# A change to a kernel

A Trainium2 kernel in raw Bass. Each change is traced through the code before it is run; then its result is given, and at the end why.

## The inputs

From the reference program:

~~~python
D_MODEL = 1024
BATCH = 1
SEQ = 512
DEPTH = 1
HEAD_DIM = 64
N_DIFF_HEADS = 4
DIFF_V_DIM = 2 * HEAD_DIM
N_SB_HEADS = 8
DIFF_QK_WIDTH = N_DIFF_HEADS * 2 * HEAD_DIM
DIFF_V_WIDTH = N_DIFF_HEADS * DIFF_V_DIM
SB_WIDTH = N_SB_HEADS * HEAD_DIM
MIX_WIDTH = DIFF_V_WIDTH + SB_WIDTH
QKV_WIDTH = 2 * DIFF_QK_WIDTH + DIFF_V_WIDTH + 3 * SB_WIDTH
QKV_SPLITS = (DIFF_QK_WIDTH, 2 * DIFF_QK_WIDTH, 2 * DIFF_QK_WIDTH + DIFF_V_WIDTH,
              2 * DIFF_QK_WIDTH + DIFF_V_WIDTH + SB_WIDTH,
              2 * DIFF_QK_WIDTH + DIFF_V_WIDTH + 2 * SB_WIDTH)
D_FF = 2816
CONV_WIDTH = 3
N_BUCKETS = 32
MAX_DISTANCE = 128
Q_BLOCK = 128
RMS_EPS = 1e-6
MIX_WIDTH_2 = D_MODEL
NSA_HEADS = MIX_WIDTH_2 // 2 // HEAD_DIM
NSA_KV_HEADS = 2
SWA_HEADS = MIX_WIDTH_2 // 2 // HEAD_DIM
SWA_KV_HEADS = 2
CMP_BLOCK = 32
CMP_STRIDE = 16
CMP_HIDDEN = 256
SEL_BLOCK = 64
SEL_TOPK = 16
SEL_Q_CHUNK = 64
NSA_WINDOW = 512
SWA_WINDOW = 128
BAND_BLOCK = 128
N_NSA_BRANCHES = 3
def setup_inputs(seed=0):
    out = dict(first_inputs(seed))
    for name, value in second_inputs(seed + 1).items():
        if name != "x":
            out[name + "_2"] = value
    return out
def setup_inputs(seed=0):
    import zlib
    import numpy as np
    out = dict(_drawn_inputs(seed))
    spreads = {}
    factors = {'lambda_q1': 3.721,
     'lambda_k1': 2.7,
     'lambda_q2': 64.0,
     'conv_b': 6.533,
     'cmp_k_pos_2': 27.021,
     'cmp_k_b1_2': 64.0,
     'cmp_v_b1_2': 21.551,
     'swa_sinks_2': 6.992}
    for name, (base, spread) in spreads.items():
        noise = np.random.default_rng([zlib.crc32(name.encode()), seed]).standard_normal(out[name].shape)
        drawn = base * np.exp(spread * noise) if base else spread * noise
        out[name] = jnp.asarray(drawn.astype(out[name].dtype))
    for name, factor in factors.items():
        out[name] = (out[name] * factor).astype(out[name].dtype)
    return out
~~~

## The kernel

This version passes the check below. Parts that the changes do not touch are left out, as marked.

~~~python
from contextlib import ExitStack
import math
import numpy as np
import concourse.bass as bass
from concourse import mybir
F32 = mybir.dt.float32
F32R = mybir.dt.float32r
I32 = mybir.dt.int32
ALU = mybir.AluOpType
ACT = mybir.ActivationFunctionType
AX_X = mybir.AxisListType.X
P = 128
# ... lines 13 to 15 left out
KC = D // P
HD = 64
FF = 2816
FC = FF // P
UNIT = 1024
RING = 6
AHEAD = RING - 1
DEEP = 4
EPS = 1e-6
LAM_INIT = 0.8 - 0.6 * math.exp(-0.3 * 0)
SCALE = HD ** -0.5
# ... lines 27 to 30 left out
CMP_BLOCK, CMP_STRIDE, CMP_HID = 32, 16, 256
NCMP = (T - CMP_BLOCK) // CMP_STRIDE + 1
# ... lines 33 to 50 left out
_at = 0
for _name, _n in (("attn_pre", KC), ("attn_post", KC), ("ffn_pre", KC), ("ffn_post", KC),
                  ("ffn1", KC), ("mix", KC), ("ffn2", KC), ("final", KC),
                  ("conv_w", 3 * 2 * FC), ("conv_b", 2 * FC), ("pos_k", 16), ("pos_v", 16),
                  ("b1_k", 2), ("b1_v", 2), ("w2_k", 2 * HD), ("w2_v", 2 * HD)):
    PARAMS[_name] = (_at, _n)
    _at += _n
N_PARAMS = _at
ROW_LAM, ROW_SUB, ROW_SBN, ROW_SINK = 0, 4 * HD, 4 * HD + 2 * HD, 4 * HD + 3 * HD
N_ROW = ROW_SINK + N_SWA
FIRST_ORDER = [6, 7, 2, 3, 4, 5, 0, 1]
LAST_ORDER = [[6, 0, 1, 2, 3, 4, 5, 7], list(range(KC)), list(range(KC))]
MOVED = (6, 0, 1, 2, 3)
WO_ORDER = [6, 0, 1, 2, 3, 4, 5, 7]
EARLY = 5
WO_NEXT = {1: (1,), 3: (2,), 4: (3,), 5: (4,), 6: (5, 6)}
GROUPS1 = [(kind, c) for c in range(4) for kind in ("sb", "diff")]
def unit_order():
    order = list(range(20, 24))
    for g, (kind, c) in enumerate(GROUPS1):
        p = 2 * c + (kind == "sb")
        order += [2 * p, 2 * p + 1]
        if g == 1:
            order += list(range(16, 20))
    order += [24 + j for j in WO_ORDER] + list(range(U_UP1, U_MIX))
    order += [U_MIX + MIX_AT[name] for name in MIX_FIRST]
    order += list(range(U_MIX + 13, U_MIX + 17))
    order += [U_MIX + (17 + CMP_AT[name] if name in CMP_AT else MIX_AT[name]) for name in FILL2_TASKS]
    return order + [U_WO2 + j for j in WO_ORDER] + list(range(U_UP3, N_UNITS))
MIX_AT = {n: i for i, n in enumerate(("q0", "q1", "q2", "q3", "ks", "kw", "kc", "vc",
                                      "qb0", "qb1", "qb2", "qb3", "kb"))}
CMP_AT = {f"{n}{t}": 4 * s + t for s, n in enumerate(("cmp_k", "cmp_v")) for t in range(4)}
MIX_FIRST = ["ks", "kw", "q0", "q1"]
FILL2_TASKS = (["kc", "vc", "q2"] + [f"cmp_k{t}" for t in range(4)] + ["q3"]
               + [f"cmp_v{t}" for t in range(4)] + ["kb", "qb0", "qb1", "qb2", "qb3"])
ORDER = unit_order()
def fill2_unit(name):
    return U_FILL2 + FILL2_TASKS.index(name)
def chunk_unit(ci):
    return (4 if ci < 4 else 8) + ci
CHUNK_BANK = [4, 5, 7, 6] + [7 - ci % 2 for ci in range(4, 16)]
EVAC2 = [n for n in MIX_FIRST + FILL2_TASKS if n in MIX_AT]
# ... lines 93 to 102 stand in the diff
        total += sum(f) if isinstance(f, tuple) else f
        if total >= count:
            return n
    raise AssertionError(count)
FILL1 = ([7] * 8 + [8] * 4) * 2 + [7] * 8 + [8] + [6] * 8
FILL1 = FILL1 + [(0, 4)] * 2 + [(3, 4)] * 4 + [(3, 0), (3, 12), (12, 6), 6]
def turn_steps(g):
    return 4 * (g + 1) + 3 * max(0, g - 1)
NEXT_LATE = {14: 46, 15: 49}
def bucket_runs():
    exact = N_BUCKETS // 2
    runs = [(b, b, b) for b in range(exact)]
    d = np.arange(exact, T)
    large = exact + (np.log(d.astype(np.float32) / exact) / math.log(MAX_DISTANCE / exact)
                     * (N_BUCKETS - exact)).astype(np.int32)
    large = np.minimum(large, N_BUCKETS - 1)
    for b in range(exact, N_BUCKETS):
        at = d[large == b]
        if len(at):
            runs.append((b, int(at[0]), int(at[-1])))
    return runs
def build(nc, weights, x_t, params, rows, table_t, bias_line, out_t):
    with ExitStack() as top:
        def sem(name):
            return top.enter_context(nc.semaphore(name))
        def sb(name, shape, dtype=F32, ctx=top):
            return ctx.enter_context(nc.sbuf_tensor(name, shape, dtype))
        row = sb("row", [P, N_ROW])
# ... lines 131 to 140 stand in the diff
        ident = sb("ident", [P, P])
        stat = sb("stat", [P, 4, 8])
        small = sb("small", [P, 64])
        tab = sb("tab", [N_DIFF, N_BUCKETS])
        gates = sb("gates", [P, TB, 3 * N_NSA])
        sb("gap1", [P, 8])
        sq = sb("sq", [P, 2, T])
        rstd = sb("rstd", [P, T])
        tmp = sb("tmp", [P, 2, T])
        with ExitStack() as scope:
            Y2 = sb("Y2", [P, KC, T], ctx=scope)
        H_hi = sb("H_hi", [P, KC, T], F32R)
        H_lo = sb("H_lo", [P, KC, T], F32R)
        with ExitStack() as scope:
            A = sb("A", [P, FC, T], ctx=scope)
            A_hi = sb("A_hi", [P, DEEP, T], F32R, scope)
            A_lo = sb("A_lo", [P, DEEP, T], F32R, scope)
            conv = sb("conv", [P, 2, 2, T], ctx=scope)
        with ExitStack() as scope:
            with ExitStack() as inner:
                kp_hi_flat = sb("kp_hi", [P, 2 * T], F32R, inner)
                kp_lo_flat = sb("kp_lo", [P, 2 * T], F32R, inner)
            L1 = sb("L1", [P, 2, T], ctx=scope)
            scratch = sb("scratch", [P, 2 * T], ctx=scope)
            with ExitStack() as inner:
                C = sb("C", [P, 8, T], ctx=inner)
            with ExitStack() as inner:
                K_f = sb("K_f", [P, 2, T], ctx=inner)
                QF = sb("QF", [P, 6, T], ctx=inner)
                B_f = sb("B_f", [P, T], ctx=inner)
                QB = sb("QB", [P, 4, T], ctx=inner)
            with ExitStack() as inner:
                T_hi = sb("T_hi", [P, KC, T], F32R, inner)
            QK = sb("QK", [P, 16, T], ctx=scope)
            V = sb("V", [P, 2, TB, T], ctx=scope)
            O = sb("O", [P, TB, D], ctx=scope)
            with ExitStack() as inner:
                T_lo = sb("T_lo", [P, KC, T], F32R, inner)
            strip = sb("strip", [P, 8, T], ctx=scope)
            L0 = sb("L0", [P, 2, T], ctx=scope)
            ident_r = sb("ident_r", [P, P], F32R, scope)
            mask_r = sb("mask_r", [P, P], F32R, scope)
            cdist = sb("cdist", [P, P], ctx=scope)
            kc2 = sb("kc2", [P, 64], ctx=scope)
            hid = sb("hid", [P, 2, 2, 2 * NCMP], ctx=scope)
        W, WT = sq, tmp
        line = O[0:N_DIFF, 0, 0:LINE]
        kpair = V[:, 1, 0:2, :]
        def as_windows(t):
            return t[:, 0:16 * 2 * NCMP].rearrange("p (j n) -> p j n", j=16)
        kp_hi, kp_lo = as_windows(kp_hi_flat), as_windows(kp_lo_flat)
        kp = as_windows(scratch)
# ... lines 193 to 199 stand in the diff
        vc4 = QF[:, 0, :]
        def cmp_L(g):
            return L1[:, g, :]
        def cmp_PT(h):
            return scratch[:, bass.ts(h, P)]
        def swa_strip(h):
            home = V[:, 1, h // 2, :]
            return home[:, (h % 2) * 256:(h % 2 + 1) * 256]
        PS = top.enter_context(nc.psum_tensor("PS", [P, 8, T], F32))
        def pc(name, k, n=1):
            a, _ = PARAMS[name]
            return par[:, a + k:a + k + n]
        loaded = [sem(f"loaded{i}") for i in range(RING)]
        hi_done = sem("hi_done")
        lo_done = sem("lo_done")
        unit_done = sem("unit_done")
        x_loaded = [sem(f"x_loaded{i}") for i in range(4)]
        x0_loaded, w0_loaded, w0_hi, w0_lo, gain_loaded = map(sem, ("x0_loaded", "w0_loaded", "w0_hi", "w0_lo", "gain_loaded"))
        par_loaded, row_loaded, tab_loaded = map(sem, ("par_loaded", "row_loaded", "tab_loaded"))
        const_done = sem("const_done")
        dve_self = sem("dve_self")
        act_self = sem("act_self")
        line_out = sem("line_out")
        out_done = sem("out_done")
        block = top.enter_context(nc.Block())
        y_done = [sem(f"y_done{i}") for i in range(3)]
        unit_end = {}
        _ended = 0
        for _u in range(N_UNITS):
            _last = [(U_DN1, 0), (U_DN2, 1), (U_DN3, 2)]
            _of = [i for d, i in _last if d + FC - 2 <= _u < d + FC]
            if _of:
                unit_end[_u] = (y_done[_of[0]], KC)
            else:
                _ended += 1
                unit_end[_u] = (unit_done, _ended)
        def wait_unit(eng, u):
            done, count = unit_end[u]
            eng.wait_ge(done, count)
        norm_summed = sem("norm_summed")
        norm_log = sem("norm_log")
        norm_inverse = sem("norm_inverse")
# ... lines 242 to 275 left out
        STAT = 6
# ... lines 277 to 286 left out
        def pe_stat(pe, n):
            pe.wait_ge(n.added, n.adds)
            mm = pe.matmul(PS[:, STAT, :], ones[:, :], n.total, start=True, stop=n.fold)
            if not n.fold:
                pe.wait_ge(n.squared, KC)
                mm = pe.matmul(PS[:, STAT, :], ones[:, :], sq[:, (KC - 1) % 2, :], start=False, stop=True)
            mm.then_inc(norm_summed, 1)
# ... lines 294 to 301 left out
        def act_fold(act, n, k):
            n.wait_ready(act, k)
            c = n.order[k]
            act.activation(H_hi[:, c, :], X[:, c, :], ACT.Copy, scale=pc(n.name, c)).then_inc(n.hi, 1)
# ... lines 306 to 315 left out
        def dve_norm(dve, n, wait=True):
# ... lines 317 to 320 left out
        def pe_first(pe, n, u0, units, late=0):
            for part in ([range(units - late), range(units - late, units)] if late else [range(units)]):
                pe.wait_ge(lo_done, u0 + part[-1] + 1)
                for k in range(KC):
                    pe.wait_ge(n.hi, k + 1)
                    c = n.order[k]
                    for j in part:
                        for w in (w_hi, w_lo):
                            pe.matmul(PS[:, j, :], w[:, (u0 + j) % RING, bass.ts(c, P)], H_hi[:, c, :],
                                      start=(k == 0 and w is w_hi), stop=False)
            for j in range(units):
                for k in range(KC):
# ... lines 333 to 335 left out
                    m = pe.matmul(PS[:, j, :], w_hi[:, (u0 + j) % RING, bass.ts(c, P)], H_lo[:, c, :],
# ... lines 337 to 347 left out
        def split_matmul(pe, out, w_slot, w_cols, h_hi, h_lo, first, last, skip=False):
            a, b = w_hi[:, w_slot, w_cols], w_lo[:, w_slot, w_cols]
# ... lines 350 to 352 left out
        def pe_chunk(pe, slot, bank, hi=H_hi, lo=H_lo):
            for k in range(KC):
                m = split_matmul(pe, PS[:, bank, :], slot, bass.ts(k, P), hi[:, k, :], lo[:, k, :],
                                 k == 0, k == KC - 1)
            m.then_inc(unit_done, 1)
        def pe_token_unit(pe, u, t, banks, width, free=None):
            for tb in range(TB):
                for kk in range(2):
                    k = 2 * t + kk
                    wh = w_hi[:, u % RING, kk * T:kk * T + width]
                    wl = w_lo[:, u % RING, kk * T:kk * T + width]
                    hh, hl = H_hi[:, k, bass.ts(tb, P)], H_lo[:, k, bass.ts(tb, P)]
# ... lines 365 to 371 left out
        def act_hi(act, u):
            if u < N_UNITS:
                slot = u % RING
                act.wait_ge(loaded[slot], 16 * (u // RING + 1))
                act.activation(w_hi[:, slot, :], stage[:, slot, :], ACT.Copy).then_inc(hi_done, 1)
        def act_next(act, u):
            act_hi(act, u + AHEAD)
        def pool_lo(pool, u):
            slot = u % RING
            pool.wait_ge(hi_done, u + 1)
            for half in range(2):
                cols = bass.ts(half, T)
                lo = pool.tensor_tensor(w_lo[:, slot, cols], stage[:, slot, cols], w_hi[:, slot, cols].bitcast(F32),
# ... lines 385 to 396 left out
        def pe_ffn(pe, inst, u_up, u_dn, norm):
# ... lines 398 to 400 left out
            for u in range(4, 2 * FC):
# ... lines 402 to 404 left out
                pe_chunk(pe, (u_up + u) % RING, pair_bank(u // 2) + u % 2)
            for f in range(FC - 2):
                pe.wait_ge(lo_done, u_dn + f + 1)
                pe.wait_ge(a_lo_done, inst * FC + f + 1)
                slot = (u_dn + f) % RING
                for at, m in enumerate(FIRST_ORDER if f == 0 else range(KC)):
                    if f == 0 and at in (2, 4, 6):
                        pe.wait_ge(zs, z0 + 2 * FC - 6 + at)
                    mm = split_matmul(pe, PS[:, m, :], slot, bass.ts(m, P), A_hi[:, f % DEEP, :], A_lo[:, f % DEEP, :],
                                      f == 0, False)
                mm.then_inc(unit_done, 1)
            pe.wait_ge(lo_done, u_dn + FC)
            for m in LAST_ORDER[inst]:
                for f in (FC - 2, FC - 1):
                    if m == LAST_ORDER[inst][0]:
                        pe.wait_ge(a_lo_done, inst * FC + f + 1)
                    mm = split_matmul(pe, PS[:, m, :], (u_dn + f) % RING, bass.ts(m, P), A_hi[:, f % DEEP, :],
                                      A_lo[:, f % DEEP, :], False, f == FC - 1)
                mm.then_inc(y_done[inst], 1)
        def act_ffn(act, inst, u_up, u_dn, convolved):
            g0 = inst * FC
            def split(f):
# ... lines 427 to 429 left out
                act.activation(A_hi[:, f % DEEP, :], A[:, f, :], ACT.Copy).then_inc(a_hi_done, 1)
# ... lines 431 to 522 left out
        def half_map(q, k, m, i, k0, nk):
            rows = slice(m * HD, (m + 1) * HD)
            return q[rows, bass.ts(i, P)], k[rows, k0:k0 + nk]
# ... lines 526 to 531 left out
        for p, (kind, c) in enumerate(GROUPS1):
            q, k = chunk1(2 * p), chunk1(2 * p + 1)
            groups1.append(len(items1))
            for i in reversed(range(TB)) if p == 7 else range(TB):
                k0, nk, s0 = full(i)
                if kind == "diff":
                    item(items1, kind="diff", i=i, keys=(k0, nk), group=p,
                         maps=[half_map(q, k, m, i, k0, nk) for m in range(2)],
                         bias=strip[:, c, s0:s0 + nk],
                         v=[V[:, 0, kb, bass.ts(c, P)] for kb in range(nk // P)],
                         out=O[:, i, bass.ts(c, P)])
                else:
                    for m in range(2):
                        h = 2 * c + m
                        item(items1, kind="sb", i=i, keys=(k0, nk), group=p,
                             maps=[half_map(q, k, m, i, k0, nk)],
                             v=[V[:, 1, kb, bass.ts(h, HD)] for kb in range(nk // P)],
                             out=O[:, i, T + h * HD:T + (h + 1) * HD])
        for p in range(8):
            c, q = p % 4, queries2(p)
            groups2.append(len(items2))
            for i in range(TB):
                if p < 4:
                    k0, nk, s0 = full(i)
                    for branch in range(2):
                        k = HOME2[("ks", "kw")[branch]]
                        for g in range(2):
                            h = 4 * g + c
                            item(items2, kind="soft", i=i, keys=(k0, nk), group=p,
# ... lines 561 to 563 left out
                                 out=O[:, i, bass.ts(h, HD)], add=(branch == 1),
# ... lines 565 to 601 left out
        at2 = Attn("at2", items2, groups2, SCALE)
        qk_evac = [sem("qk_evac1"), sem("qk_evac2")]
        T_PS, PV_PS = 3, 5
        cm = {k: sem("cm_" + k) for k in (
            "raw", "kp", "kp_hi", "kp_lo", "mlp", "pre_t", "hid", "kv", "kv_sb", "none", "blank", "z", "zz", "s", "l", "e", "p", "t", "pt", "pv", "used")}
        def wait_evac(eng, a, group):
            if a is at1:
                eng.wait_ge(qk_evac[0], 2 * group + 2)
            else:
                names = [f"q{group}" if group < 4 else f"qb{group - 4}"]
                names += ["ks", "kw"] if group < 4 else ["kb"]
                eng.wait_ge(qk_evac[1], 1 + max(EVAC2.index(name) for name in names))
        def hook(a, engine, step, what):
            a.hooks[engine].setdefault(step, []).append(what)
# ... lines 616 to 627 left out
        def dve_evac2(dve, name):
            u = fill2_unit(name) if name in FILL2_TASKS else U_MIX + MIX_FIRST.index(name)
            wait_unit(dve, u)
            dve.tensor_tensor(HOME2[name], PS[:, BANK2.get(name, 6), :], rstd[:, :], ALU.mult).then_inc(qk_evac[1], 1)
        for e, name in enumerate(FILL2_TASKS):
            at = filled(FILL2, fill2_steps(name)) + 1
            hook(at2, "act", at + 1, lambda act, u=U_FILL2 + e: act_next(act, u))
            hook(at2, "pool", at + 1, lambda pool, u=U_FILL2 + e: pool_lo(pool, u + AHEAD))
            if name in MIX_AT:
                hook(at2, "dve0", at, lambda dve, name=name: dve_evac2(dve, name))
        hook(at1, "pe0", 2, lambda pe: pe.wait_ge(v_ready[0], 2 * TB))
        hook(at1, "dve0", groups1[1], lambda dve: dve.wait_ge(strips_done[0], 17))
        hook(at2, "pe0", 2, lambda pe: pe.wait_ge(v_ready[1], TB))
        v_ready = [sem("v_ready1"), sem("v_ready2")]
        def pe_attn(pe, a, fill=None, per_item=()):
# ... lines 643 to 646 left out
            for n in range(len(items) + 3):
# ... lines 648 to 654 left out
                if it is not None and (it.kind == "diff" or n % 2 == 0):
                    pair = [it] if it.kind == "diff" else [it, items[n + 1]]
                    maps = [(x, m) for x in pair for m in range(len(x.maps))]
                    if it.map0 >= 2:
                        pe.wait_ge(a.s_read, it.map0 - 1)
                    for cols in pieces(it.nk):
                        last = cols.stop == it.nk
                        for x, m in maps:
                            q, k = x.maps[m]
                            mm = pe.matmul(PS[:, x.bank[m], cols], q, k[:, cols], start=True,
                                           stop=(not last or x.kind != "sb"))
                            if last and (x.kind == "soft" or m == 1):
                                mm.then_inc(a.qk_done, 1)
# ... lines 668 to 672 left out
                if 2 <= n < len(items) + 2:
# ... lines 674 to 677 left out
                    for kb in range(it.nk // P):
                        mm = pe.transpose(PS[:, T_PS + it.n % 2, bass.ts(kb, P)], W[:, it.n % 2, bass.ts(kb, P)], ident[:, :])
                    mm.then_inc(a.turned, 1)
                run_fill(late)
                if n >= 3:
# ... lines 683 to 686 left out
                    for kb in range(it.nk // P):
                        mm = pe.matmul(PS[:, PV_PS, 0:it.dv], WT[:, it.n % 2, bass.ts(kb, P)], it.v[kb],
                                       start=(kb == 0), stop=(kb == it.nk // P - 1))
                    mm.then_inc(a.pv_done, 1)
                for what in a.hooks["pe"].get(n, []):
                    what(pe)
        def act_attn(act, a, link, after):
            items = a.items
            for n in range(len(items) + 2):
# ... lines 696 to 728 left out
                if n >= 2:
# ... lines 730 to 733 left out
                    act.activation(WT[:, it.n % 2, 0:it.nk], PS[:, T_PS + it.n % 2, 0:it.nk], ACT.Copy).then_inc(a.wt_ready, 1)
# ... lines 735 to 807 left out
        def pe_turn1(pe, b, g):
# ... lines 809 to 813 left out
            else:
                pe.wait_ge(at2.o_done, groups2[6] if g < 6 else len(items2))
# ... lines 816 to 819 left out
            for i in range(TB):
                mm = pe.transpose(PS[:, bank, bass.ts(i, P)], O[:, i, bass.ts(k, P)], ident[:, :])
                if i == TB - 1:
                    mm.then_inc(o_turned[b], 1)
                yield
# ... lines 825 to 827 left out
        def act_turn1(act, b, g):
            act.wait_ge(o_turned[b], g + 1)
            act.activation(turned(b, g)[0], PS[:, 7, :], ACT.Copy).then_inc(o_hi[b], 1)
# ... lines 831 to 834 left out
        def pe_wo1(pe, b, at, groups):
            u, j = (U_WO, U_WO2)[b] + at, WO_ORDER[at]
            for g in groups:
                hi, lo = turned(b, g)
                pe.wait_ge(o_split[b], g + 1)
                cols = bass.ts(TURN_ORDER[b][g], P)
                for x, (w, h) in enumerate(((w_hi, hi), (w_hi, lo), (w_lo, hi))):
                    mm = pe.matmul(PS[:, j, :], w[:, u % RING, cols], h, start=(g == 0 and x == 0),
                                   stop=(g == 7 and x == 2))
                    if g == 7 and x == 2:
                        mm.then_inc(unit_done, 1)
                    yield
        def pe_chunk_steps(pe, u, bank):
            pe.wait_ge(lo_done, u + 1)
            for k in range(KC):
                for x, (w, h) in enumerate(((w_hi, H_hi), (w_hi, H_lo), (w_lo, H_hi))):
                    mm = pe.matmul(PS[:, bank, :], w[:, u % RING, bass.ts(k, P)], h[:, k, :],
                                   start=(k == 0 and x == 0), stop=(k == KC - 1 and x == 2))
                    if k == KC - 1 and x == 2:
                        mm.then_inc(unit_done, 1)
                    yield
        def pe_wo_early(pe, b, a):
            yield from pe_turn1(pe, b, 0)
            for g in range(1, 6):
                yield from pe_turn1(pe, b, g)
                if g == 1:
                    pe.wait_ge(lo_done, (U_WO, U_WO2)[b] + 1)
                    pe.wait_ge(qk_evac[b], 16 if b == 0 else len(EVAC2))
                yield from pe_wo1(pe, b, 0, [g - 1])
            yield from pe_wo1(pe, b, 0, [5])
            pe.wait_ge(a.s_read, sum(len(it.maps) for it in a.items))
            for at in range(1, 3):
                pe.wait_ge(lo_done, (U_WO, U_WO2)[b] + at + 1)
                yield from pe_wo1(pe, b, at, range(6))
        def pe_fill1(pe):
            for ci in range(4, 16):
                pe.wait_ge(qk_evac[0], ci - 1)
                yield from pe_chunk_steps(pe, chunk_unit(ci), CHUNK_BANK[ci])
            yield from pe_wo_early(pe, 0, at1)
        def pe_mlp(pe, name):
            s, t = name[4] == "v", int(name[5])
            u = fill2_unit(name)
            if t == 0:
                pe.wait_ge(cm["kp_lo"], s + 1)
                if s == 1:
                    pe.wait_ge(cm["mlp"], 1)
# ... lines 881 to 894 stand in the diff
        def pe_fill2(pe):
            for name in FILL2_TASKS:
                if name in CMP_AT:
                    yield from pe_mlp(pe, name)
                    continue
                if name == "kc":
                    pe.wait_ge(rcol_done, 2)
                elif name == "vc":
                    pe.wait_ge(v_ready[1], TB)
                else:
                    pe.wait_ge(qk_evac[1], EVAC2.index({"q2": "kc"}.get(name, EVAC2[EVAC2.index(name) - 1])) + 1)
                yield from pe_chunk_steps(pe, fill2_unit(name), BANK2.get(name, 6))
            yield from pe_wo_early(pe, 1, at2)
        def pe_wo_rest(pe, b, a):
            def run(steps):
                for _ in steps:
                    pass
            for at in range(3, EARLY):
                pe.wait_ge(lo_done, (U_WO, U_WO2)[b] + at + 1)
                if WO_ORDER[at] == 3:
                    pe.wait_ge(a.wt_ready, len(a.items) - 1)
                run(pe_wo1(pe, b, at, range(6)))
                run(pe_turn1(pe, b, at + 3))
            for g in (6, 7):
                for at in range(EARLY):
                    run(pe_wo1(pe, b, at, [g]))
            for at in range(EARLY, KC):
                pe.wait_ge(lo_done, (U_WO, U_WO2)[b] + at + 1)
                if at == EARLY:
                    pe.wait_ge(a.wt_ready, len(a.items))
                    pe.wait_ge(a.o_done, len(a.items))
                run(pe_wo1(pe, b, at, range(8)))
        head_sq = sem("head_sq")
        head_sum = sem("head_sum")
        head_ln = sem("head_ln")
        head_root = sem("head_root")
        head_mul = sem("head_mul")
        gain_ready = sem("gain_ready")
        def head_group(p):
            heads = 1 if GROUPS1[p][0] == "diff" else 2
            k = TURN_ORDER[0][p]
            cols = O[:, :, bass.ts(k, P)]
            done = groups1[p + 1] if p < 7 else len(items1)
            return cols, heads, done
        def pool_head_square(p):
            def what(pool):
                cols, _, done = head_group(p)
                pool.wait_ge(at1.o_done, done)
                z = scratch[:, 0:T].rearrange("p (i d) -> p i d", i=TB)
                pool.tensor_tensor(z, cols, cols, ALU.mult).then_inc(head_sq, 1)
            return what
        def pool_head_scale(p):
            def what(pool):
                cols, heads, _ = head_group(p)
                pool.wait_ge(head_root, p + 1)
                if heads == 1:
                    x = cols
# ... lines 952 to 958 left out
                else:
                    x = cols.rearrange("p i (h d) -> p i h d", h=2)
# ... lines 961 to 997 left out
            at = filled(FILL1, 24 * 12 + turn_steps(g)) + 1
            hook(at1, "act0", at, lambda act, g=g: act_turn1(act, 0, g))
            hook(at1, "dve0", at, lambda dve, g=g: dve_turn1(dve, 0, g))
        rcol_turned = sem("rcol_turned")
        rcol_done = sem("rcol_done")
        def pe_rcol(pe, n):
            pe.wait_ge(norm_inverse, n.at)
            for tb in range(TB):
                mm = pe.transpose(PS[:, STAT, bass.ts(tb, P)], rstd[:, bass.ts(tb, P)], ident[:, :])
            mm.then_inc(rcol_turned, 1)
        def dve_rcol(dve, b):
            dve.wait_ge(rcol_turned, b + 1)
            dve.tensor_copy(rcol[:, :], PS[:, STAT, :].rearrange("p (b c) -> p b c", b=TB)[:, :, 0]).then_inc(rcol_done, 1)
        swa_done = sem("swa_done")
        gate_e = sem("gate_e")
        def dve_gates(dve):
            dve.wait_ge(gate_e, 1)
            dve.tensor_scalar(gates[:, :, :], gates[:, :, :], 1.0, None, ALU.add).then_inc(gate_e, 1)
            dve.wait_ge(gate_e, 2)
            dve.reciprocal(gates[:, :, :], gates[:, :, :]).then_inc(gate_e, 1)
            dve.wait_ge(gate_e, 3)
        hook(at2, "dve0", 1, dve_gates)
        lam_e = sem("lam_e")
        def pool_windows(s):
            def what(pool):
                pool.wait_ge(cm["raw"], 64 * (s + 1))
                if s == 1:
                    wait_unit(pool, fill2_unit("cmp_k3"))
                win = bass.AP(tensor=kpair.tensor, offset=kpair.offset,
                              ap=[kpair.ap[0], [2, 16], [T, 2], [CMP_STRIDE, NCMP]])
                pos = pc("pos_k" if s == 0 else "pos_v", 0, 16).unsqueeze(2).unsqueeze(3).to_broadcast([P, 16, 2, NCMP])
                pool.tensor_tensor(kp.rearrange("p j (g c) -> p j g c", g=2), win, pos, ALU.add).then_inc(cm["kp"], 1)
            return what
        def act_windows(s):
            def what(act):
                act.wait_ge(cm["kp"], s + 1)
                act.activation(kp_hi, kp, ACT.Copy).then_inc(cm["kp_hi"], 1)
            return what
        def pool_windows_lo(s):
            def what(pool):
                pool.wait_ge(cm["kp_hi"], s + 1)
                pool.tensor_tensor(kp_lo, kp, kp_hi.bitcast(F32), ALU.subtract).then_inc(cm["kp_lo"], 1)
# ... lines 1040 to 1056 stand in the diff
            for s in range(2):
                for half in range(2):
                    at = s * CMP_HID + half * P
                    act.activation(hid[:, s, half, :], PS[:, 7, at:at + 2 * NCMP], ACT.Gelu_apprx_tanh,
                                   bias=pc("b1_k" if s == 0 else "b1_v", half)).then_inc(cm["hid"], 1)
            act.preload_act_table_set("natural_log_exp_and_others")
        def pe_second(pe):
            pe.wait_ge(cm["hid"], 4)
            for g in range(2):
                for half in range(2):
                    pe.matmul(PS[g * HD:(g + 1) * HD, 7, P:P + NCMP], pc("w2_k", half * HD, HD),
                              hid[:, 0, half, g * NCMP:(g + 1) * NCMP], start=(half == 0), stop=(half == 1))
            for i in range(4):
                for g in range(2):
                    for half in range(2):
                        mm = pe.matmul(PS[32 * i:32 * i + NCMP, 7, g * HD:(g + 1) * HD],
                                       hid[:, 1, half, g * NCMP:(g + 1) * NCMP], pc("w2_v", half * HD, HD),
                                       start=(half == 0), stop=(half == 1))
            mm.then_inc(cm["kv"], 1)
        def dve_blank_values(dve):
            dve.memset(kc2[:, :], 0.0).then_inc(cm["none"], 1)
            dve.wait_ge(cm["pre_t"], 1)
            dve.memset(vc4, 0.0).then_inc(cm["none"], 1)
        def act_second(act):
            act.wait_ge(cm["kv"], 1)
            act.wait_ge(cm["none"], 2)
            for g in range(2):
                rows = slice(g * HD, (g + 1) * HD)
                act.activation(kc2[rows, g * 32:g * 32 + NCMP], PS[rows, 7, P:P + NCMP], ACT.Copy).then_inc(cm["kv_sb"], 1)
            for i in range(4):
                rows = slice(32 * i, 32 * i + NCMP)
                act.activation(vc4.rearrange("p (g i d) -> p g i d", g=2, i=TB)[rows, :, i, :],
                               PS[rows, 7, 0:2 * HD].rearrange("p (g d) -> p g d", g=2), ACT.Copy).then_inc(cm["kv_sb"], 1)
        def pe_cmp_s(half):
            def what(pe):
                pe.wait_ge(cm["kv_sb"], 6)
                if half == 1:
                    pe.wait_ge(cm["z"], 4)
                for r in (2 * half, 2 * half + 1):
                    for i in range(TB):
                        mm = pe.matmul(PS[:, 7, bass.ts(4 * (r % 2) + i, 64)], QF[:, 2 + r, bass.ts(i, P)], kc2[:, :],
                                       start=True, stop=True)
                mm.then_inc(cm["s"], 1)
            return what
        def cmp_logits(g):
            return cmp_L(g).rearrange("p (h c) -> p h c", c=32)[:, :, 0:NCMP]
# ... lines 1103 to 1107 left out
        def dve_cmp_logits(half):
            def what(dve):
                dve.wait_ge(cm["s"], half + 1)
# ... lines 1111 to 1113 left out
                for g in range(2):
                    z = cmp_L(g).rearrange("p (h i c) -> p h i c", h=4, i=4)
                    for r in (2 * half, 2 * half + 1):
                        dve.scalar_tensor_tensor(out=z[:, r, :, 0:NCMP], in0=dist[:, :, 0:NCMP], scalar=slope(4 * g + r),
                                                 in1=zs[:, r % 2, :, g, 0:NCMP], op0=ALU.mult, op1=ALU.add).then_inc(cm["z"], 1)
            return what
        def dve_cmp_shift(g):
            def what(dve):
# ... lines 1122 to 1129 left out
                dve.tensor_tensor(cmp_logits(g), cmp_logits(g), mx.unsqueeze(2).to_broadcast([P, 16, NCMP]),
# ... lines 1131 to 1153 left out
        def dve_cmp_weigh(g):
            def what(dve):
                mx = small[:, 32:48]
                dve.wait_ge(cm["zz"], 4 * g + 4)
                dve.tensor_tensor(cmp_logits(g), cmp_logits(g), mx.unsqueeze(2).to_broadcast([P, 16, NCMP]),
                                  ALU.mult).then_inc(cm["p"], 1)
            return what
        def pe_cmp_turn(g):
            def what(pe):
# ... lines 1163 to 1166 left out
                for r in range(4):
                    mm = pe.transpose(PS[:, 7, bass.ts(r, P)], cmp_L(g)[:, bass.ts(r, P)], ident[:, :])
                mm.then_inc(cm["t"], 1)
            return what
        def act_cmp_turn(g):
            def what(act):
                act.wait_ge(cm["t"], g + 1)
                act.activation(scratch[:, bass.ts(g, T)], PS[:, 7, :], ACT.Copy).then_inc(cm["pt"], 1)
            return what
        def pe_cmp_pv(pair):
            def what(pe):
                pe.wait_ge(cm["pt"], 2)
                if pair >= 1:
                    pe.wait_ge(cm["used"], pair)
                for h in (2 * pair, 2 * pair + 1):
                    mm = pe.matmul(PS[:, 7, bass.ts(h % 2, 256)], cmp_PT(h), vc4[:, bass.ts(h // 4, 256)], start=True, stop=True)
                mm.then_inc(cm["pv"], 1)
            return what
        def dve_cmp_add(pair):
            def what(dve):
                dve.wait_ge(cm["pv"], pair + 1)
                o = O[:, :, bass.ts(pair, P)].rearrange("p i (h d) -> p h i d", h=2)
                dve.tensor_tensor(o, PS[:, 7, :].rearrange("p (h i d) -> p h i d", h=2, i=TB), o, ALU.add).then_inc(cm["used"], 1)
            return what
        def dve_swa_late(dve):
            dve.wait_ge(cm["kp"], 2)
            for h in range(4):
                dve.tensor_scalar(swa_strip(h), swa_strip(h + 4), 16.0, None, ALU.mult).then_inc(swa_done, 1)
        hook(at2, "act", 2, lambda act: act_next(act, U_NAT + 3))
        hook(at2, "pool", 2, lambda pool: pool_lo(pool, U_NAT + 3 + AHEAD))
        hook(at2, "dve0", groups2[4], lambda dve: dve.wait_ge(swa_done, 4))
        hook(at2, "dve", filled(FILL2, fill2_steps("q3")) + 4, dve_swa_late)
        for s, at in ((0, filled(FILL2, fill2_steps("kc")) + 5), (1, filled(FILL2, fill2_steps("cmp_k3")) + 2)):
            hook(at2, "pool", at, pool_windows(s))
            hook(at2, "act", at + 1, act_windows(s))
            hook(at2, "pool", at + 2, pool_windows_lo(s))
        for s in range(2):
            hook(at2, "act0", filled(FILL2, fill2_steps(("cmp_k3", "cmp_v3")[s])) + 1, act_hidden(s))
        at = filled(FILL2, fill2_steps("cmp_v3")) + 2
        hook(at2, "pe", at, pe_hidden)
        hook(at2, "act", at + 1, act_gelu)
        hook(at2, "dve0", at + 2, dve_blank_values)
        hook(at2, "pe", at + 3, pe_second)
        hook(at2, "act", at + 4, act_second)
        for half in range(2):
            hook(at2, "dve", at + 3 + half, dve_cmp_blank(half))
            hook(at2, "pe", at + 5 + 3 * half, pe_cmp_s(half))
            hook(at2, "dve", at + 6 + 3 * half, dve_cmp_logits(half))
        for g in range(2):
            hook(at2, "dve", at + 10 + g, dve_cmp_shift(g))
            hook(at2, "act", at + 11 + g, act_cmp_exp(g))
            hook(at2, "dve", at + 12 + g, dve_cmp_probs(g))
            hook(at2, "dve", at + 13 + g, dve_cmp_weigh(g))
            hook(at2, "pe", at + 14 + 2 * g, pe_cmp_turn(g))
            hook(at2, "act", at + 15 + 2 * g, act_cmp_turn(g))
        for pair in range(4):
            hook(at2, "pe", at + 18 + 2 * pair, pe_cmp_pv(pair))
            hook(at2, "dve", at + 19 + 2 * pair, dve_cmp_add(pair))
        for g in range(6):
            at = filled(FILL2, fill2_steps("qb3") + turn_steps(g)) + 1
            hook(at2, "act0", at, lambda act, g=g: act_turn1(act, 1, g))
            hook(at2, "dve0", at, lambda dve, g=g: dve_turn1(dve, 1, g))
        @block.sync
        def _(sp):
            def load(u0, u1):
                for u in range(u0, u1):
                    if u >= RING:
                        wait_unit(sp, u - RING)
                    sp.dma_start(stage[:, u % RING, :], weights[ORDER[u]]).then_inc(loaded[u % RING], 16)
            first = weights[ORDER[0]]
            sp.dma_start(stage[:, 0, 0:T], first[:, 0:T]).then_inc(w0_loaded, 16)
            sp.dma_start(stage[:, 0, T:UNIT], first[:, T:UNIT]).then_inc(loaded[0], 16)
            load(1, 2)
            for pair in range(1, 4):
                sp.dma_start(X[:, 2 * pair:2 * pair + 2, :], x_t[:, 2 * pair:2 * pair + 2, :]).then_inc(x_loaded[pair], 16)
                if pair < 3:
                    load(pair + 1, pair + 2)
            sp.dma_start(par[:, KC:], params[:, KC:]).then_inc(par_loaded, 16)
            sp.dma_start(tab[:, :], table_t).then_inc(tab_loaded, 16)
            sp.dma_start(row[:, :], rows.to_broadcast([P, N_ROW])).then_inc(row_loaded, 16)
            load(4, fill2_unit("kc") + RING)
            sp.wait_ge(qk_evac[1], EVAC2.index("kc") + 1)
            for s in range(2):
                if s == 1:
                    load(fill2_unit("kc") + RING, fill2_unit("vc") + RING + 1)
                    sp.wait_ge(cm["kp"], 1)
                    sp.wait_ge(qk_evac[1], EVAC2.index("vc") + 1)
                for g in range(2):
                    src = QF[g * HD:(g + 1) * HD, s, :]
                    sp.dma_start(kpair[0:HD, g, :], src).then_inc(cm["raw"], 16)
                    sp.dma_start(kpair[HD:P, g, 0:T - 1], src[:, 1:T]).then_inc(cm["raw"], 16)
            load(fill2_unit("vc") + RING + 1, N_UNITS)
            for k in range(KC):
                sp.wait_ge(n_final.scaled, k + 1)
                sp.dma_start(out_t[:, k, :], Y2[:, k, :]).then_inc(out_done, 16)
            sp.wait_ge(out_done, 16 * KC)
        @block.gpsimd
        def _(pool):
            def run(u0, u1):
                for u in range(u0, u1):
                    pool_lo(pool, u)
            pool.memset(ones[:, :], 1.0 / D).then_inc(const_done, 1)
            pool.memset(ident[:, :], 0.0).then_inc(const_done, 1)
# ... lines 1270 to 1272 left out
            pool.affine_select(out=ident[:, :], in_=ident[:, :], compare_op=ALU.not_equal, fill=1.0, base=0,
# ... lines 1274 to 1277 left out
            pool.tensor_copy(ident_r[:, :], ident[:, :]).then_inc(const_done, 1)
            pool.tensor_copy(mask_r[:, :], strip[:, N_DIFF, 0:P]).then_inc(const_done, 1)
            pool.wait_ge(w0_hi, 1)
            pool.tensor_tensor(w_lo[:, 0, 0:T], stage[:, 0, 0:T], w_hi[:, 0, 0:T].bitcast(F32),
                               ALU.subtract).then_inc(w0_lo, 1)
            pool.wait_ge(hi_done, 1)
            pool.tensor_tensor(w_lo[:, 0, T:UNIT], stage[:, 0, T:UNIT], w_hi[:, 0, T:UNIT].bitcast(F32),
# ... lines 1285 to 1313 left out
            pool_attn(pool, at2)
            run(U_WO2 + AHEAD, N_UNITS)
        @block.scalar
        def _(act):
# ... lines 1318 to 1328 left out
            act.activation(w_hi[:, 0, 0:T], stage[:, 0, 0:T], ACT.Copy).then_inc(w0_hi, 1)
# ... lines 1330 to 1332 left out
            act.activation(w_hi[:, 0, T:UNIT], stage[:, 0, T:UNIT], ACT.Copy).then_inc(hi_done, 1)
            act_fold(act, n_attn_pre, 1)
            act_hi(act, 1)
            for pair in range(1, 4):
                for k in (2 * pair, 2 * pair + 1):
                    act_fold(act, n_attn_pre, k)
                act_hi(act, pair + 1)
# ... lines 1340 to 1351 left out
            for ci in range(4):
# ... lines 1353 to 1356 left out
                if ci == 1:
                    act.wait_ge(rcol_done, 1)
                    for tb in range(TB):
                        act.activation(V[:, 1, tb, :], PS[:, tb, :], ACT.Copy,
# ... lines 1361 to 1366 left out
            act.dma_start(strip[:, 0:N_DIFF, :], bass.AP(
# ... lines 1368 to 1376 left out
            for at, j in enumerate(WO_ORDER):
                wait_unit(act, U_WO + at)
                act_square(act, n_attn_post, at, PS[:, j, :])
                if at < KC - 1:
                    act.activation(QK[:, j, :], PS[:, j, :], ACT.Copy).then_inc(n_attn_post.ready, 1)
# ... lines 1382 to 1391 left out
            for k, m in enumerate(LAST_ORDER[0]):
                act.wait_ge(y_done[0], k + 1)
                act_square(act, n_ffn_post, k, PS[:, m, :])
                if m in MOVED:
                    act.activation(Y2[:, m, :], PS[:, m, :], ACT.Copy).then_inc(y_moved, 1)
# ... lines 1397 to 1419 left out
            for tb in (3, 0, 1, 2):
                act.activation(V[:, 0, tb, 0:NAT2], PS[:, NAT_BANK[tb], 0:NAT2], ACT.Copy,
# ... lines 1422 to 1424 left out
            act_attn(act, at2, link, after)
# ... lines 1426 to 1442 left out
        def _(pe):
            pe.wait_ge(const_done, 1)
            pe_warm(pe, 11)
            for kk in range(2):
                pe.wait_ge((w0_lo, lo_done)[kk], 1)
                pe.wait_ge(n_attn_pre.done, kk + 1)
                for tb in range(TB):
                    h, l = H_hi[:, kk, bass.ts(tb, P)], H_lo[:, kk, bass.ts(tb, P)]
                    wh, wl = w_hi[:, 0, bass.ts(kk, T)], w_lo[:, 0, bass.ts(kk, T)]
# ... lines 1452 to 1459 left out
            def chunk(ci):
                u = chunk_unit(ci)
                pe.wait_ge(lo_done, u + 1)
                pe_chunk(pe, u % RING, CHUNK_BANK[ci])
# ... lines 1464 to 1497 left out
            pe_attn(pe, at2, fill2, FILL2)
            for _ in fill2:
                pass
            pe_wo_rest(pe, 1, at2)
# ... lines 1502 to 1504 left out
        def _(dve):
# ... lines 1506 to 1582 left out
            dve_attn(dve, at2, link, after)
# ... lines 1584 to 1602 left out
def kernel(**inp):
# ... lines 1604 to 1606 left out
    def chunks(w):
        w = w.reshape(KC, P, -1, P)
        return w.transpose(2, 1, 0, 3).reshape(-1, P, UNIT)
    def by_token(w):
        wide = np.zeros((D, T), f32)
        wide[:, :w.shape[1]] = w
        return wide.reshape(4, 2, P, T).transpose(0, 2, 1, 3).reshape(4, P, UNIT)
# ... lines 1614 to 1618 left out
    def cmp1(w):
        return w.reshape(4, 4, P, CMP_HID).transpose(0, 2, 1, 3).reshape(4, P, UNIT)
# ... lines 1621 to 1629 left out
    weights = np.concatenate([
        chunks(qk), by_token(dv), by_token(sv), chunks(np.asarray(inp["w_o"][0])),
        up(np.asarray(inp["w_up"][0])), np.asarray(inp["w_down"][0]).reshape(FC, P, UNIT),
        up(np.asarray(inp["ffn1_w_in_2"][0])), np.asarray(inp["ffn1_w_out_2"][0]).reshape(FC, P, UNIT),
# ... lines 1634 to 1636 left out
        up(np.asarray(inp["ffn2_w_in_2"][0])), np.asarray(inp["ffn2_w_out_2"][0]).reshape(FC, P, UNIT)], axis=0)
    assert weights.shape[0] == N_UNITS
    def cols(v):
        return np.asarray(v).reshape(-1, P).T
    params = np.concatenate(
        [cols(inp[n]) for n in ("attn_pre_norm", "attn_post_norm", "ffn_pre_norm", "ffn_post_norm",
# ... lines 1643 to 1662 left out
~~~

## The check

Each version is built for the chip and then run in the instruction-level simulator with its race detector on. The run must end, and the outputs must be finite and agree with the reference within bounds. A version can fail by a data race, a semaphore race, a deadlock, NaN or inf, wrong values, a read of memory that it has not written, or a refusal by the build. The simulator fills memory that was never written with NaN and refuses most reads of bytes that still belong to an earlier tile.

## Change 1, to the kernel above

~~~diff
--- before.py
+++ after.py
@@ -93,10 +93,10 @@
 BANK2 = {"ks": 0, "kw": 1, "q0": 2, "q1": 3, "vc": 7}
 NAT_BANK = [4, 5, 7, 2]
 TURN_ORDER = [[c if kind == "diff" else 4 + c for kind, c in GROUPS1], [0, 1, 2, 3, 4, 6, 5, 7]]
-FILL2 = [4] * 48 + [6] * 4 + [0] + [6] * 4 + [0] + [3] * 8 + [0] + [3] * 8 + [0] + [3] * 8
+FILL2 = [4] * 40 + [3] * 16 + [0] + [3] * 8 + [0] + [3] * 8 + [0] + [3] * 8 + [0]
 FILL2 = FILL2 + [(0, 4), 0] + [(0, 4), (3, 0)] * 5 + [(3, 12), (12, 6), 6]
 def fill2_steps(name):
-    return sum(12 if n in CMP_AT else 24 for n in FILL2_TASKS[:FILL2_TASKS.index(name) + 1])
+    return sum(8 if n in CMP_AT else 24 for n in FILL2_TASKS[:FILL2_TASKS.index(name) + 1])
 def filled(table, count):
     total = 0
     for n, f in enumerate(table):
@@ -131,10 +131,11 @@
         epsc = sb("epsc", [P, 1])
         rcol = sb("rcol", [P, TB])
         sb("gap0", [P, 8])
-        w_hi = sb("w_hi", [P, RING, UNIT], F32R)
         with ExitStack() as scope:
+            sb("under", [P, RING, UNIT], ctx=scope)
             stage = sb("stage", [P, RING, UNIT], ctx=scope)
-        w_lo = sb("w_lo", [P, RING, UNIT], F32R)
+        w_both = sb("w_both", [P, 2, RING, UNIT], F32R)
+        w_hi, w_lo = w_both[:, 0, :, :], w_both[:, 1, :, :]
         X = sb("X", [P, KC, T])
         par = sb("par", [P, N_PARAMS])
         ones = sb("ones", [P, P])
@@ -193,7 +194,7 @@
         def LM(m, n):
             return (L0, L1)[m][:, n % 2, :]
         def hidden(s):
-            return QF[0:2 * NCMP, 0, s * CMP_HID:(s + 1) * CMP_HID]
+            return QF[0:2 * NCMP, s, :]
         HOME2 = {"ks": K_f[:, 0, :], "kw": K_f[:, 1, :], "kb": B_f[:, :], "kc": QF[:, 0, :], "vc": QF[:, 1, :]}
         for r in range(4):
             HOME2[f"q{r}"], HOME2[f"qb{r}"] = QF[:, 2 + r, :], QB[:, r, :]
@@ -881,14 +882,12 @@
                 else:
                     pe.wait_ge(qk_evac[1], EVAC2.index("vc") + 1)
             pe.wait_ge(lo_done, u + 1)
-            o = PS[0:2 * NCMP, 7, 0:CMP_HID]
+            o = PS[0:2 * NCMP, 7, :].rearrange("p (x c) -> p x c", x=2)
             for j4 in range(4):
                 j, cols = 4 * t + j4, slice(j4 * CMP_HID, (j4 + 1) * CMP_HID)
-                pe.matmul(o, kp_hi[:, j, :], w_hi[:, u % RING, cols], start=(j == 0), stop=False)
+                pe.matmul(o, kp_hi[:, j, :], w_both[:, :, u % RING, cols], start=(j == 0), stop=False)
                 yield
-                pe.matmul(o, kp_hi[:, j, :], w_lo[:, u % RING, cols], start=False, stop=False)
-                yield
-                mm = pe.matmul(o, kp_lo[:, j, :], w_hi[:, u % RING, cols], start=False, stop=(j == 15))
+                mm = pe.matmul(o[:, 0, :], kp_lo[:, j, :], w_hi[:, u % RING, cols], start=False, stop=(j == 15))
                 if j4 == 3:
                     mm.then_inc(unit_done, 1)
                 yield
@@ -1040,17 +1039,18 @@
             return what
         def act_hidden(s):
             def what(act):
-                act.wait_ge(cm["raw"], 64)
+                act.wait_ge(cm["raw"], 64 * (s + 1))
                 wait_unit(act, fill2_unit(("cmp_k3", "cmp_v3")[s]))
-                act.activation(hidden(s), PS[0:2 * NCMP, 7, 0:CMP_HID], ACT.Copy).then_inc(cm["mlp"], 1)
+                act.activation(hidden(s), PS[0:2 * NCMP, 7, :], ACT.Copy).then_inc(cm["mlp"], 1)
             return what
         def pe_hidden(pe):
             pe.wait_ge(cm["mlp"], 2)
             for s in range(2):
                 for half in range(2):
                     at = s * CMP_HID + half * P
-                    mm = pe.transpose(PS[:, 7, at:at + 2 * NCMP], hidden(s)[:, bass.ts(half, P)],
-                                      ident[0:2 * NCMP, 0:2 * NCMP])
+                    for part in range(2):
+                        mm = pe.matmul(PS[:, 7, at:at + 2 * NCMP], hidden(s)[:, bass.ts(2 * part + half, P)],
+                                       ident[0:2 * NCMP, 0:2 * NCMP], start=(part == 0), stop=(part == 1))
             mm.then_inc(cm["pre_t"], 1)
         def act_gelu(act):
             act.wait_ge(cm["pre_t"], 1)
~~~

### Trace

1. Hunks in order.
 - FILL2 goes from 48 fours and spaced groups to 40 fours, 16 threes, and groups of eight threes with zeros; `fill2_steps` counts 8 per cmp unit.
 - `w_hi` and `w_lo` become views of one `w_both`, with a dummy `under` allocated below `stage`.
 - `hidden(s)` becomes `QF[0:62, s, :]`, 512 wide.
 - `pe_mlp` uses all 512 columns of bank 7 and yields 8 times per unit.
 - `act_hidden` waits `cm["raw"]` at 64*(s+1) and copies 512 columns.
 - `pe_hidden` replaces each transpose by two accumulating matmuls against `ident`.

2. Does the fill table match the yields? The three chunks kc, vc, q2 give 72, cmp_k 4*8=32 gives 104, q3 128, cmp_v 160, kb 184, qb0 208, qb1 232, qb2 256, qb3 280. The table gives 40*4=160, 16*3=48 for 208, then 24 three times for 280. It has 84 entries; the old one had 48+4+1+4+1+8+1+8+1+8=84. The turn part therefore starts at the same step.

3. Finish steps are kc 5, vc 11, q2 17, k0..k3 19, 21, 23, 25, q3 31, v0..v3 33, 35, 37, 39, kb 47, qb0 55, qb1 64, qb2 73, qb3 82. Is each `lo_done` early enough? Unit e gets its low part from the pool hook at finish(e-5)+2. k2 takes it at 7 and is used at 22. k3 takes it at 13, used at 24. q3 takes it at 19, used at 26. v0 takes it at 21, used at 32. v3 takes it at 27, used at 38; kb at 33, used at 40; qb0 at 35, used at 48. All precede use.

4. Loads on SP: units e=6 and 7 need kc and vc done (steps 5, 11). SP then waits `cm["kp"]` 1 (pool step 10) and the vc evacuation (DVE step 12), issues the vc copies, and loads e=8, which needs q2 (17). Act asks for e=8 at step 21. Nothing there waits on a later step.

5. Windows for s=1: pool step 27 waits unit cmp_k3, finished at PE 25; act 28 and pool 29 follow. PE needs `cm["kp_lo"]` 2 at step 32. `dve_swa_late` at 35 waits `cm["kp"]` 2, given at 27. That protects `kpair`, which it overwrites.

6. The zero between kb and qb0 is gone. Can PE step 48 deadlock? qb0 reuses bank 6, so PE waits the kb evacuation, placed at "dve0" step 48. DVE must first finish step 47, whose hook `dve_cmp_logits(0)` (at=41, at+6=47) waits `cm["s"]` from the PE hook of step 46. QK of items 46 and 47 goes out at PE step 46, and PV of item 44 at step 47. All of those are issued before step 48's fill. The passing table has a similar demand: `pe_cmp_pv(1)` at at+20 waits `used` from the DVE hook at at+19, though at the end of PE's step rather than amid it. The DVE loop itself is left out, so a need in step 47 for PV of item 45 cannot be excluded by print. The printed distances speak against it: PV trails by three steps.

7. Do later users get their queries in time? Group 4 starts at item 64 and qb0 evacuates at DVE 56. qb1 goes at 65, qb2 at 74, qb3 at 83; each chunk after qb0 still has its zero step. The "dve0" wait at 64 for `swa_done` is met by step 35. The cmp hooks run from 41 to 41+25=66, while turns into bank 7 begin after step 83.

8. Layout. Before, `w_hi` took 24 KiB and `stage` shared its address with `w_lo`. Now `under` occupies the first 24 KiB and `stage` the next 24. After the scope closes, `w_both` starts at `under`: plane 0 lies where `under` was, plane 1 exactly over `stage`. Row size 6*1024*4 bytes matches, so `w_lo` remains in place over `stage`, and `w_hi` overlaps neither. The total is unchanged. Nobody reads `under`.

9. Uses such as `w_hi[:, slot, cols]` and `w_hi[:, 0, 0:T].bitcast(F32)` slice an access pattern instead of a tensor; `hidden(s)[:, ...]` already slices one in the old code. The moving operand `w_both[:, :, u % RING, cols]` is [128, 2, 256]: plane step 6144 elements, 512 columns in all. The Trainium skill's TensorE page allows 128x512 moving for every dtype. Both planes are written by then: `lo_done` ≥ u+1 follows `hi_done` through `pool_lo`, and both are waited before use.

10. Accumulation in bank 7, partitions 0 to 61. j=0 has start=True and writes all 512 columns, setting their bits. `kp_lo` with `w_hi` then adds to columns 0 to 255; j=1 to 15 add to both halves. The right half gets no `stop=True`. By the PSUM page, last_mm has no observable effect, and the bits stay set. The left half is hi*hi + lo*hi and the right hi*lo, the same three products as before.

11. Does someone else own the new columns 256 to 511 meanwhile? vc used bank 7, and t==0 of cmp_k waits its evacuation. q2 and q3 use bank 6; transposes use 3 and 4, PV 5. For s=1, PE waits `cm["mlp"]` 1, signalled by the full 512-column read. No overlap remains.

12. `hidden(1)` now overwrites vc's home `QF[:, 1, :]`. Its readers are SP's DMAs of s=1, which bring `cm["raw"]` to 128. Act waits `64 * (s + 1)` = 128. The second four start only after `cm["kp"]` 1, itself after raw 64, so 64 cannot be met by mixed increments. vc's evacuation precedes those DMAs by `qk_evac[1]`. `hidden(0)` covers all of `QF[0:62, 0]`; kc's DMAs are counted by 64. The later `vc4` memset waits `pre_t`.

13. `pe_hidden`: lhsT is [62, 128], rhs `ident[0:62, 0:62]`, output [128, 62], each fp32. For half=1, part 0 takes columns 128:256 and part 1 takes 384:512, the low product's matching columns. start clears the bank's bits, but part 1 follows its own part 0 at once; earlier regions (0, 128, 256) are finished and keep their data. PE waits `cm["mlp"]` 2, so the act reads of bank 7 and the writes of `hidden` are complete. `pre_t` hangs on the last matmul, and MATMULs complete in order.

14. Signals: `unit_done` still rises once per unit at j4==3, on the second matmul of the pair, after both weight reads.

15. Weighing: no certain fault appears. The riskiest new access is act's write to `QF[0:62, 1, :]`, closed by `act.wait_ge(cm["raw"], 64 * (s + 1))`. The residual risk is the tight wait at PE step 48 with the DVE loop unseen, plus any builder dislike of the two-plane operand. The forecast is a pass.

Verdict before the run: it passes the check (chance of passing: 83 in 100).

### Result

The version failed with a data race.

~~~text
RaceCondition: Single-core race (core 0)
READ(O) without proper synchronization with prior op WRITE(O) which is DVE instruction #1101, but this READ is only synchronized with DVE instructions through #1100.
Prior Instruction I-15315 : DVE TensorTensor wait:S[cm_pv]>=4 out=[dt.float32@O_set+384:[[4096, 128], [64, 2], [1024, 4], [1, 64]]] in=[dt.float32@PS_set+3584:[[4096, 128], [1, 512]], dt.float32@O_set+384:[[4096, 128], [64, 2], [1024, 4], [1, 64]]] op=AluOpType.add  update:S[cm_used]++1
Current Instruction I-15318 : DVE TensorScalarPtr wait:S[at2_o_done]>=63 out=[dt.float32@O_set+3520:[[4096, 128], [1, 64]]] in=[dt.float32@PS_set+2560:[[4096, 128], [1, 64]], dt.float32@stat_set+30:[[32, 128], [1, 1]], dt.float32@O_set+3520:[[4096, 128], [1, 64]]] op0=AluOpType.mult reverse0=False op1=AluOpType.add reverse1=False apply_transpose=False is_tensor_scalar_addr=False is_scalar_tensor_tensor=True is_tensor_tensor_scan=False negate_second_output=False  update:S[at2_o_done]++1
~~~

## Trying a fix

I-15315 is `dve_cmp_add(3)`: cm_pv>=4, O offset 384, heads 6 and 7. I-15318, waiting at2_o_done>=63, is item 63's addition at offset 3520: block 3, head 7. Nothing orders its read of O after that write. Moving `cmp_v3` from step 47 to 39 makes `at` 41 instead of 49, so the adds move from DVE steps 68, 70, 72, 74 to 60, 62, 64, 66, before items 0 to 63 have finished heads 0 to 7. Likely `dve_cmp_add(1)` at 62 also precedes item 60, whose branch 0 overwrites head 3, block 3 and loses the compressed part. A wait before item 63 alone would leave that loss. The adds must follow item 63; anchoring PV and add hooks to `groups2[4]` supplies this and keeps the early projections.

~~~diff
--- before.py
+++ after.py
@@ -1221,6 +1221,6 @@
             hook(at2, "act", at + 15 + 2 * g, act_cmp_turn(g))
         for pair in range(4):
-            hook(at2, "pe", at + 18 + 2 * pair, pe_cmp_pv(pair))
-            hook(at2, "dve", at + 19 + 2 * pair, dve_cmp_add(pair))
+            hook(at2, "pe", groups2[4] + 3 + 2 * pair, pe_cmp_pv(pair))
+            hook(at2, "dve", groups2[4] + 4 + 2 * pair, dve_cmp_add(pair))
         for g in range(6):
             at = filled(FILL2, fill2_steps("qb3") + turn_steps(g)) + 1
~~~

With `groups2[4]` at 64, PV runs at PE steps 67, 69, 71, 73 and the adds at DVE steps 68, 70, 72, 74, the passing kernel's positions. Item 63 is then finished before heads 6 and 7 are added, and no branch 0 output overwrites a sum. Bank 7 is free before the turns from step 84. No space or semaphore count changes. The remaining risk is a later fault that the stopped run hid, such as values in the two-plane product; a pass is likely. Chance of passing: 88 in 100.

The patched version passed the check.

The pass bears out the moved adds as the cause, though the patched version was not run on a chip. The patch cures the race; that item 60 would have overwritten a sum rests on left-out lines and was not tested alone. The DVE loop is left out as well: the message puts item 63's addition after `dve_cmp_add(3)` of step 66, and that it comes before step 68 is inferred. Not every add had to follow item 63: heads 0, 1, 4 and 5 of pairs 0 and 2 are written last by items up to 31, and pair 1's head 3 by item 62, so only pair 3 has to be ordered against item 63. It gives up the earlier PV and adds and keeps the rest of the change. The hooks no longer follow `at`, so a later `at` would need both places recomputed, since `pe_cmp_pv` waits `cm["pt"]`.

## Why change 1 failed

The rule is on the Trainium skill's VectorE page: the DRAIN after every DVE op does not make a same-engine read after write safe. Such a pair on VectorE needs a wait or an explicit drain between the two. The racing read covers the tail of the add's output, the place where that page measured stale columns, so a chip is at risk. Before the change the late hook steps protected these lines: every item that writes heads 0 to 7 came before the first add, so none read or overwrote a sum.

The trace in hindsight. Step 7 went wrong: "The cmp hooks run from 41 to 41+25=66, while turns into bank 7 begin after step 83." The range is right, but it was tested only against bank 7. The other operand of `dve_cmp_add`, `O[:, :, bass.ts(pair, P)]`, was never set against the items that write it. The printed `groups2` loop gives 16 items to each of the first four groups, heads `4 * g + c`, so head 3 is open until item 62 and head 7 until item 63. `pe_attn` issues PV under `if n >= 3`, hence step 65 for item 62 and step 66 for item 63. Pair 1, at 62, comes before head 3 is finished, and the message shows pair 3, at 66, before item 63's addition.

Step 2 noted that the turn part keeps its start, but not that the hooks placed by the end of `cmp_v3` slide eight steps against the items. Step 15 therefore named the wrong access as riskiest. The finish steps counted in step 3 hold.

To carry over. When a shorter fill table moves hooks that are placed by it, recompute each hook's step and compare it with the item steps that read or write any operand the hook touches, the accumulated output included, not only its PSUM bank.
